# A change to a kernel

A Trainium2 kernel in raw Bass. Each change is traced through the code before it is run; then its result is given, and at the end why.

## The inputs

From the reference program:

~~~python
D_MODEL = 1024
BATCH = 1
SEQ = 512
DEPTH = 2
MIX_WIDTH = 2 * D_MODEL
HEAD_DIM = 64
BLOCK = 128
SWA_HEADS = (MIX_WIDTH // 4) // HEAD_DIM
SWA_KV_HEADS = SWA_HEADS // 4
SWA_WINDOW = 128
FOX_HEADS = (MIX_WIDTH // 4) // HEAD_DIM
SSM_HEAD_DIM = 64
SSM_HEADS = (MIX_WIDTH // 2) // SSM_HEAD_DIM
SSM_GROUPS = 2
SSM_STATE = 128
SSM_CONV = 4
SSM_CHUNK = 128
MEM_TOKENS = 256
MEM_HEADS = 4
MEM_HEAD_DIM = D_MODEL // MEM_HEADS
ROPE_THETA = 10000.0
EPS = 1e-6
NEG_INF = -1e30
SWA_W = SWA_HEADS * HEAD_DIM
SWA_KV_W = SWA_KV_HEADS * HEAD_DIM
FOX_W = FOX_HEADS * HEAD_DIM
SSM_W = SSM_HEADS * SSM_HEAD_DIM
SSM_BC_W = SSM_GROUPS * SSM_STATE
SSM_CONV_W = SSM_W + 2 * SSM_BC_W
IN_SPLITS = (SWA_W, SWA_KV_W, SWA_KV_W, SWA_W,
             FOX_W, FOX_W, FOX_W, FOX_HEADS, FOX_W,
             SSM_W, SSM_CONV_W, SSM_HEADS)
IN_W = SWA_W + 2 * SWA_KV_W + SWA_W + 4 * FOX_W + FOX_HEADS + SSM_W + SSM_CONV_W + SSM_HEADS
GRID_W = 64
CTX_LEN = 256
NA_HEADS = 6
def setup_inputs(seed=0):
    out = dict(first_inputs(seed))
    for name, value in second_inputs(seed + 1).items():
        if name != "x":
            out[name + "_2"] = value
    return out
def setup_inputs(seed=0):
    import zlib
    import numpy as np
    out = dict(_drawn_inputs(seed))
    spreads = {}
    factors = {'swa_sinks': 8.0,
     'ssm_norm_w': 2.934,
     'norm_xq_w': 8.0,
     'norm_mem_w': 8.0,
     'ctx_2': 2.879,
     'na_q_norm_2': 8.0,
     'na_k_norm_2': 8.0,
     'na_rpb_2': 6.704,
     'hg_norm_2': 2.961}
    for name, (base, spread) in spreads.items():
        noise = np.random.default_rng([zlib.crc32(name.encode()), seed]).standard_normal(out[name].shape)
        drawn = base * np.exp(spread * noise) if base else spread * noise
        out[name] = jnp.asarray(drawn.astype(out[name].dtype))
    for name, factor in factors.items():
        out[name] = (out[name] * factor).astype(out[name].dtype)
    return out
~~~

## The kernel

This version passes the check below. Parts that the changes do not touch are left out, as marked.

~~~python
import concourse.bass as bass
from concourse import mybir
from contextlib import ExitStack
import numpy as np
P = 128
D_MODEL, SEQ, DEPTH, MEM, CTX = 1024, 512, 2, 256, 256
KT = D_MODEL // P
ALL = SEQ + CTX
HD = 64
EPS = 1e-6
NEG = -1e30
GRID, NA_COLS, RPB_ROWS = 64, 16, 15
# ... lines 13 to 35 left out
def build(nc, names, out):
    f32 = mybir.dt.float32
    ALU, ACT, AX = mybir.AluOpType, mybir.ActivationFunctionType, mybir.AxisListType
    T = SEQ
    ctx = ExitStack()
    with ctx:
# ... lines 42 to 44 left out
        h_sb = sb("h_sb", KT * ALL)
# ... lines 46 to 57 left out
        cond = sb("cond", 256)
# ... lines 59 to 65 left out
        sums = nc.dram_tensor("sums", (SEQ, D_MODEL), f32).ap()
        tokens = nc.dram_tensor("tokens", (ALL, D_MODEL), f32).ap()
        banks = [ctx.enter_context(nc.psum_tensor(f"bank{i}", [P, 512], f32)) for i in range(6)]
# ... lines 69 to 108 left out
        spread_read = sem("spread_read")
# ... lines 110 to 125 left out
        full_for_act, full_for_dve = sem("full_for_act"), sem("full_for_dve")
        freed_by_act, freed_by_dve = sem("freed_by_act"), sem("freed_by_dve")
        act_step, dve_step = sem("act_step"), sem("dve_step")
# ... lines 129 to 138 left out
        act_output = sem("act_output")
# ... lines 140 to 142 left out
        UNITS = {"swa": 10, "fox": 17, "ssm": 20, "mod": 48, "out1": 16, "mem": 32,
# ... lines 144 to 155 left out
        def place_units():
            left, used, places = {n: n - RING for n in range(RING)}, {}, []
            for _, l, phase in ORDER:
# ... lines 159 to 186 left out
            def link(self, ins, s=None, wait=True):
                s = s or self.step
                self.done[s.name] = self.done.get(s.name, 0) + 1
                ins.then_inc(s, 1)
                if wait:
                    self.eng.wait_ge(s, self.done[s.name])
# ... lines 193 to 232 left out
        def mem_units():
            q, k, v = tiles(0, 8, T), tiles(4096, 8, MEM), tiles(6144, 2, D_MODEL)
# ... lines 235 to 246 left out
        first_gate = [sum(UNITS[p] for _, m, p in ORDER[:ORDER.index((2, l, "hgrn")) + 1]) - GATE_UNITS for l in range(DEPTH)]
# ... lines 248 to 275 left out
        def _(sp):
# ... lines 277 to 284 left out
            for blk, l, phase in ORDER:
# ... lines 286 to 289 left out
                for n in range(UNITS[phase]):
                    if phase == "na" and n == 6:
# ... lines 292 to 294 left out
                        sp.dma_start(work[:, RPB_AT:RPB_AT + RPB_WIDTH], names["bias"][l]).then_inc(table_in, 16)
# ... lines 296 to 303 left out
                    slot, _, earlier = places[unit]
# ... lines 305 to 319 left out
        FD, FD2, CHUNKS, HEADS = slice(32, 48), slice(96, 112), SEQ // P, 16
        SUM_BANKS = (0, 1, 6)
        xbc = tiles(0, 12, T)
        xs_tok, b_tok = tiles(6144, CHUNKS, D_MODEL), tiles(10240, 8, P)
        prev = h_sb[:, 0:3072].rearrange("p (c n) -> p c n", c=3)
        xs_dec = h_sb[:, 3072:4096].rearrange("p (r n) -> p r n", r=2)
        e_off = h_sb[:, 4096:5120].rearrange("p (r n) -> p r n", r=2)
        diff = h_sb[:, 5120:6144].rearrange("p (r n) -> p r n", r=2)
# ... lines 328 to 334 left out
        tok = small[:, 0:192]
# ... lines 336 to 343 left out
        EARLY_GROUPS = 4
# ... lines 345 to 347 left out
        SPANS = (slice(0, T), slice(T, ALL))
# ... lines 349 to 415 left out
        def mod_row(g):
            return (e_off, diff)[g // 2][:, g % 2, :] if g < 4 else mod_rows[g % 4]
# ... lines 418 to 462 left out
        h_tok = tiles(0, 6, D_MODEL)
# ... lines 464 to 490 left out
        sums_tok = h_tok[:, 0:CHUNKS, :]
        def spread_of(both, q):
            return [] if both and q < N_QUADS - 1 else [(n, spread[n if both else 2 * q + n]) for n in range(2)]
        def pe_second(pe, me, claim, freed, all_read, mm, weights, project, project_tokens, quarter_squares, add_quarters, attention, unit):
            def project2(b, src, reader="act", fresh=False, parts=range(2)):
                for s in parts:
                    claim(b + s, reader)
                w = weights()
# ... lines 499 to 506 left out
            def tokens2(b, src, grid=None):
                claim(b, "act")
                claim(b + 1, "act")
                w = weights()
# ... lines 511 to 639 left out
            def out2(l, head_sums):
                early, held = (0, 1, 2, 3, 4, 6), []
                of = lambda n, s: banks[2 * n + s][:, 0:(T, CTX)[s]]
                for n in range(2):
                    for s in parts_of(l):
                        claim(2 * n + s, "dve")
                    held.append(weights())
# ... lines 647 to 667 left out
            def experts(both):
                n_tok = 6 if both else 4
                w = weights()
# ... lines 671 to 733 left out
                def transpose_one_hots(q):
                    for n in [*(n for n, _ in spread_of(both, q)), *[2] * both]:
# ... lines 736 to 750 left out
                def expert_pass(what, operand, rounds, reader, between=None):
                    base = first_bank[what]
                    groups = slot_groups(both)
                    for r in range(rounds):
                        w = []
                        for g, (bank, wide, members) in enumerate(groups):
                            if r == 0:
                                claim(base + bank, None)
                            while len(w) <= members[-1]:
                                w.append(weights(2))
# ... lines 761 to 774 left out
                        next(at["scatter"], None)
# ... lines 776 to 784 left out
                def transpose_hidden():
                    for n, (m, _, _) in enumerate(slot_groups(both)):
# ... lines 787 to 793 left out
                at = {"scatter": iter(())}
# ... lines 795 to 824 left out
                if not both:
                    for _ in at["scatter"]:
# ... lines 827 to 839 left out
                for f in range(KT):
# ... lines 841 to 845 left out
                    for j in range(CHUNKS):
                        ins = mm(banks[b][:, j * P:(j + 1) * P], sums_tok[:, j, fs], ident, False, j == CHUNKS - 1)
                    ins.then_inc(full_for_dve, 1)
            def second_layer(l):
# ... lines 850 to 862 left out
                for n in range(9):
# ... lines 864 to 867 left out
                    if n == 3 and not need_ctx(l):
                        for _ in range(KT):
# ... lines 870 to 876 left out
                def conv_inputs():
                    for n in range(6):
                        w = weights()
# ... lines 880 to 904 left out
        def act_second(act, me, A, bank_full, evacuate, squares, quarters, deviations, logs, attention):
            def await_input():
                act.wait_ge(act_input, me.nth(act_input))
            def norms(l, shift, both=True, fresh=True):
                if not fresh:
                    for _ in range(KT // 2):
# ... lines 911 to 920 left out
                for s in range(1 + both):
                    for k in range(KT):
                        await_input()
                        o = h[:, k, SPANS[s]]
                        if s == both and k == KT - 1:
                            me.link(A(o, o, ACT.Identity, bias=modc(l, shift, k, s)))
                            me.notify(operand_ready)
                        else:
                            me.link(A(o, o, ACT.Identity, bias=modc(l, shift, k, s)), operand_ready, wait=False)
# ... lines 930 to 937 left out
            def gate_logs(d):
                if d == 0:
                    await_input()
                    me.link(A(lbv[:, 6:12], lbv[:, 0:6], ACT.Abs))
                    me.link(A(lbv[:, 6:12], lbv[:, 6:12], ACT.Exp, scale=-1.0))
                    me.link(A(lbv[:, 6:12], lbv[:, 6:12], ACT.Ln, bias=1.0))
# ... lines 944 to 946 left out
                me.link(A(e, e, ACT.Exp, scale=-1.0))
                me.link(A(e, e, ACT.Ln, bias=1.0), act_output, wait=False)
            def gate_keys(d):
                for n in range(3):
# ... lines 951 to 953 left out
                    me.link(A(e, e, ACT.Exp, scale=-1.0))
                    me.link(A(e, e, ACT.Ln, bias=1.0), act_output, wait=False)
# ... lines 956 to 960 left out
            def key_exponentials(i):
# ... lines 962 to 964 left out
                for c in range(N_CH):
                    cs = slice(c * P, (c + 1) * P)
                    me.link(A(k_exp[:, cs], keys_log[:, cs], ACT.Exp, bias=ends[:, c:c + 1], scale=-1.0),
                            key_exp_ready if c == N_CH - 1 else None, wait=False)
            def key_tile(l, i):
                p, d = PASSES[i]
                w = slice(0, width(l))
                me.link(A(key_tiles[i % 2][:, w], hg_z[:, 3 * d + p, w], ACT.Exp), wait=False)
            def query_exponentials(l, i):
                p, d = PASSES[i]
                w = slice(0, width(l))
                me.link(A(q_exp(l, i)[:, w], hg_a[d][:, p, w], ACT.Exp), wait=False)
                me.link(A(last_decs[i % 2], chunk_ends(p, d), ACT.Exp), act_output, wait=False)
            def level_exponentials(l, i, n):
# ... lines 979 to 982 left out
                me.link(A(v, v, ACT.Exp), level_exp if i and n < POOL_LEVELS else act_output, wait=False)
            def hgrn(l):
                w, hn = slice(0, width(l)), head_norm_at(l)
                def pair_out():
                    bank_full()
                    for s in parts_of(l):
                        me.link(A(acc_o[:, SPANS[s]], banks[4 + s][:, 0:(T, CTX)[s]], ACT.Copy), freed_by_act,
                                wait=s == parts_of(l)[-1])
                    me.link(A(hn[:, w], acc_o[:, w], ACT.Square), squares_ready, wait=False)
                def head_deviations():
                    for s in parts_of(l):
                        bank_full()
                        me.link(A(hn[:, SPANS[s]], banks[6 + s][:, 0:(T, CTX)[s]], ACT.Ln, scale=1.0 / HD, bias=EPS),
                                freed_by_act, wait=s == parts_of(l)[-1])
                    me.link(A(hn[:, w], hn[:, w], ACT.Exp, scale=-0.5), root_ready, wait=False)
# ... lines 998 to 1001 left out
                def top_out(i, ci):
# ... lines 1003 to 1008 left out
                    for n, (_, m, early, late) in enumerate(blocks):
                        rows, cols = slice(early, early + m), slice(late, late + m)
                        me.link(A(of_tile[rows, :, cols], of_bank[rows, :, cols], ACT.Copy),
# ... lines 1012 to 1014 left out
                for i in range(len(PASSES)):
                    for ci in range(N_CH):
# ... lines 1017 to 1020 left out
                        if ci == 0 and i in (2, 4):
                            pair_out()
# ... lines 1023 to 1036 left out
                pair_out()
                head_deviations()
            def experts(both):
# ... lines 1040 to 1042 left out
                for n in range(2 * n_tok):
                    j, g = n // 2, n % 2
                    if n == 2:
                        await_input()
                        me.link(A(aff[:, 0:n_tok * 16], aff[:, 0:n_tok * 16], ACT.Exp), act_output)
# ... lines 1048 to 1051 left out
                def gathered_out(q):
                    for n in range(6 if both else 4):
                        bank_full()
# ... lines 1055 to 1066 left out
                def gate_out(q):
                    for m, _, _ in slot_groups(both):
                        bank_full()
                        me.link(A(hidden[m], banks[first_bank["gate", q] + m][:, :], ACT.Silu), freed_by_act)
                        me.notify(act_output)
                def hidden_out():
                    for n, (m, _, _) in enumerate(slot_groups(both)):
# ... lines 1074 to 1080 left out
                def down_out(q, half):
                    cols = slice(half * 512, half * 512 + 512)
                    for m, _, _ in slot_groups(both):
                        o = out_c[:, q, cols] if m == 2 else out_e[:, 2 * q + m, cols]
# ... lines 1085 to 1100 left out
            def second_layer(l):
                logs()
                norms(l, 0, True, l == 0)
                def head_deviations(n):
                    w = slice(0, width(l) if n < 3 else ALL)
                    for s in head_parts(l, n):
                        bank_full()
                        me.link(A(head_sq[n][:, SPANS[s]], banks[4 + s][:, 0:(T, CTX)[s]], ACT.Ln, scale=1.0 / HD,
                                  bias=EPS), freed_by_act, wait=SPANS[s].stop == w.stop)
                    me.link(A(head_sq[n][:, w], head_sq[n][:, w], ACT.Exp, scale=-0.5), root_ready, wait=False)
# ... lines 1111 to 1159 left out
        def dve_second(dve, me, V, bank_full, await_, norm, attention):
# ... lines 1161 to 1169 left out
            def add_gated(l, gate, order, both):
                for n in range(KT):
                    for s in range(1 + both):
                        bank_full()
# ... lines 1174 to 1203 left out
            def head_norms(l):
# ... lines 1205 to 1214 left out
                for n in range(6):
                    for s in head_parts(l, n):
                        t = (na_q if n < 3 else na_k)[:, n % 3, SPANS[s]]
                        tmp, turned = acc_o[:, SPANS[s]], rstd[:, SPANS[s]]
                        bank_full()
# ... lines 1220 to 1234 left out
            def gates(l):
# ... lines 1236 to 1240 left out
                await_(act_output)
# ... lines 1242 to 1249 left out
                for d in range(2):
                    if d:
                        await_(act_output)
# ... lines 1253 to 1261 left out
                    for n in range(3):
                        t = b[:, n, :]
                        await_(act_output)
# ... lines 1265 to 1273 left out
            def hgrn(l):
# ... lines 1275 to 1277 left out
                def level(i, n):
                    await_(act_output)
                    me.link(late_queries(V, l, i, n), scaled_ready if n == 6 else None, wait=False)
                def queries(i):
                    await_(act_output)
# ... lines 1283 to 1296 left out
                for i, (p, d) in enumerate(PASSES):
# ... lines 1298 to 1300 left out
                    for ci in range(N_CH):
                        c, last = FLOW[d][ci], ci == N_CH - 1
                        first = me.done.get(product_done.name, 0) + 1
                        for k, b in enumerate((0, 2, 1, 3)):
                            if not wanted(l, c):
                                break
                            bank_full()
# ... lines 1308 to 1323 left out
                        if not wanted(l, c):
                            bank_full()
# ... lines 1326 to 1335 left out
            def choose(both):
                me.link(V.memset(left, -1.0))
                bank_full()
# ... lines 1339 to 1344 left out
                await_(act_output)
# ... lines 1346 to 1348 left out
                for s in range(1 + both):
                    rows = CTX_ROWS if s else slice(0, 16)
                    bank_full()
# ... lines 1352 to 1360 left out
                bank_full()
# ... lines 1362 to 1370 left out
            def chosen_tokens(q, both):
                n = 2 + both
                bank_full()
# ... lines 1374 to 1385 left out
            def experts(l, both):
# ... lines 1387 to 1392 left out
                def scattered(q):
                    for f in range(KT):
                        bank_full()
# ... lines 1396 to 1401 left out
                earlier = iter(())
                for q in range(N_QUADS):
                    if q + 1 < N_QUADS:
                        chosen_tokens(q + 1, both)
                    for _ in range(3):
                        next(earlier, None)
                    for m, _, _ in slot_groups(both):
                        await_(act_output)
                        bank_full()
# ... lines 1411 to 1414 left out
                    for _ in range(3):
                        next(earlier, None)
# ... lines 1417 to 1420 left out
                    for _ in earlier:
# ... lines 1422 to 1424 left out
                for _ in earlier:
                    pass
                if both:
                    for s in (1, 0):
                        for n in range(KT):
                            bank_full()
# ... lines 1431 to 1457 left out
        def _(pool):
# ... lines 1459 to 1463 left out
            for n in range(CHUNKS):
                V.dma_start(sums[n * P:(n + 1) * P, :], zeros).then_inc(zeros_stored, 16)
            pool.wait_ge(zeros_stored, 16 * CHUNKS)
# ... lines 1467 to 1530 left out
        def _(pe):
# ... lines 1532 to 1548 left out
            def mm(o, a, b, first, last):
                return nc.tensor.matmul(o, a, b, start=first, stop=last, skip_group_check=True)
            def weights(kt=KT):
                n = unit[0]
                unit[0] += 1
                slot, use, _ = places[n]
                pe.wait_ge(w_loaded[slot], 16 * use)
                return room(slot).rearrange("p (k n) -> p k n", k=kt)
            def project(b, rhs, n, reader="act", some=(0,), pieces=1, freer=None, fresh=False):
                if 0 in some:
                    claim(b, freer or reader)
                for piece in some:
                    w = weights()
# ... lines 1562 to 1570 left out
            def project_tokens(b, lhs, n, reader="act"):
                claim(b, reader)
                w = weights()
# ... lines 1574 to 1591 left out
            def in_pieces(n_units, per, rhs, lhs=None, token_major=()):
                for n in range(n_units):
                    b = 2 + n % 2
                    claim(b, None)
                    w = weights()
                    for piece in range(per):
                        if n in token_major:
                            steps = [(j, k) for j in range(CHUNKS * piece // per, CHUNKS * (piece + 1) // per)
# ... lines 1600 to 1613 left out
            def attention(units, scores_in, turned, beside=None, out_banks=(6, 7)):
# ... lines 1615 to 1617 left out
                for i in range(len(us) + 2):
# ... lines 1619 to 1633 left out
                    if beside is not None:
                        next(beside, None)
# ... lines 1636 to 1651 left out
                    if beside is not None:
                        next(beside, None)
# ... lines 1654 to 1672 left out
                for _ in beside or ():
                    pass
            def first_layer(l):
# ... lines 1676 to 1679 left out
                projected = {}
                for n in range(10):
                    if 2 <= n < 7:
                        pe.wait_ge(freed_by_act, projected[n - 2])
                        claim(4 + n % 2, "dve")
                        mm(banks[4 + n % 2][:, :], cst(C_ROT1), flat((n - 2) * T, T), True, True).then_inc(full_for_dve, 1)
                    if n == 5:
                        project_tokens(n % 4, htok, CHUNKS)
                    else:
                        project(n % 4, hk, T, fresh=n == 0)
                    projected[n] = freed["act"]
                if l == 0:
                    pe.wait_ge(rest_in, 32)
                pe.wait_ge(operand_ready, me.nth(operand_ready))
                attention(swa_units(l), scores_in, turned, in_pieces(17, 2, hk, htok, range(9, 13)))
                all_read("act")
                pe.wait_ge(operand_ready, me.nth(operand_ready))
                attention(fox_units(l), scores_in, turned, in_pieces(8, 4, hk))
                for n in range(12):
                    project(n % 4, hk, T, freer="raw")
                id16 = const[FD, C_IDENT + 32:C_IDENT + 48]
                claim(4, "dve")
                for c in range(CHUNKS):
                    cs = slice(c * P, (c + 1) * P)
                    mm(banks[4][:, c * 16:c * 16 + 16], gates[FD, cs], id16, True, True)
                    mm(banks[4][:, 64 + c * 16:80 + c * 16], acs[FD, cs], id16, True, True)
                    ins = mm(banks[4][:, 128 + c * 16:144 + c * 16],
                             acs[FD, (c + 1) * P - 1:(c + 1) * P].to_broadcast([16, P]), id16, True, True)
                ins.then_inc(full_for_dve, 1)
                def mod_unit(n):
                    if n == 35:
                        add_mod_rows(1)
# ... lines 1712 to 1723 stand in the diff
                def add_mod_rows(q):
                    for _ in range(4):
                        pe.wait_ge(mod_rows_ready, me.nth(mod_rows_ready))
                    if q == 2:
                        claim(7, "act")
                    for j in range(4):
                        ins = mm(banks[7][32 * j:32 * j + 32, :], cst(C_PICK + 4 - 2 * q, 32), mod_row(4 * q + j), q == 0, q == 2)
                    if q == 2:
# ... lines 1732 to 1740 stand in the diff
                        b = (2 * c + g) % 4
                        claim(b, "dve")
                        for j in range(4):
# ... lines 1744 to 1749 stand in the diff
                        ins = nc.tensor.transpose(banks[g][:, c * P:(c + 1) * P],
                                                  xbc[:, 8 + g, c * P:(c + 1) * P], ident)
                    ins.then_inc(full_for_act, 1)
                for g in range(2):
                    b = (0, 3)[g]
                    claim(b, "dve")
                    for c in range(CHUNKS):
                        cs = slice(c * P, (c + 1) * P)
                        ins = mm(banks[b][:, cs], xbc[:, 8 + g, cs], xbc[:, 10 + g, cs], True, True)
                    ins.then_inc(full_for_dve, 1)
                all_read("act")
                for c in range(CHUNKS - 1):
                    for g in range(2):
                        pe.wait_ge(operand_ready, me.nth(operand_ready))
# ... lines 1764 to 1770 stand in the diff
                    if hh >= HEADS:
                        return
                    b, rows = SUM_BANKS[hh % 3], (FD, FD2)[hh % 2]
                    claim(b, None)
                    one = const[rows, C_IDENT + rows.start + hh:C_IDENT + rows.start + hh + 1]
                    mm(banks[b][:, :], one.to_broadcast([16, P]), acs[rows, :], True, True).then_inc(full_for_act, 1)
# ... lines 1777 to 1787 stand in the diff
                    claim(b, "dve")
                    for c in range(CHUNKS):
                        for earlier in range(1 + (c > 0)):
                            for hh in (2 * t, 2 * t + 1):
                                rows = slice(hh % 2 * 64, hh % 2 * 64 + 64)
                                cs, hs = slice(c * P, (c + 1) * P), slice(hh * 64, hh * 64 + 64)
                                if earlier:
                                    ins = mm(banks[b][rows, cs], prev[:, c - 1, hs], c_off[hh % 4][:, cs], False, True)
                                else:
                                    ins = mm(banks[b][rows, cs], xs_tok[:, c, hs], m_dec[hh % 4][:, cs], True, c == 0)
                    ins.then_inc(full_for_dve, 1)
                add_mod_rows(2)
                hm = lambda k: h[:, k, T:ALL]
                yk = lambda k: y[:, k, :]
                for n in range(4):
                    if n == 2:
                        quarter_squares(6, hk, T)
                    if n == 3:
                        add_quarters(6, T)
                    project(n, yk, T, "dve", (0,), 2)
                pe.wait_ge(mod_rows_ready, me.nth(mod_rows_ready))
                claim(4, "dve")
                for n in range(4):
                    ins = nc.tensor.transpose(banks[4][:, n * P:(n + 1) * P], mod_sums[:, n * P:(n + 1) * P], ident)
                ins.then_inc(full_for_dve, 1)
                for n in range(4):
                    project(n, yk, T, "dve", (1,), 2, fresh=n == 0)
                quarter_squares(4, hm, MEM)
                for n in range(4):
                    if n == 1:
                        add_quarters(4, MEM)
                    project(n, yk, T, "dve", (0, 1), 2)
# ... lines 1820 to 1836 left out
            pe_second(pe, me, claim, freed, all_read, mm, weights, project, project_tokens, quarter_squares, add_quarters, attention, unit)
        @block.scalar
        def _(act):
            me = Engine(act, act_step)
            A = nc.scalar.activation
            def bank_full():
                act.wait_ge(full_for_act, me.nth(full_for_act))
            def evacuate(o, i, func=ACT.Copy, **kw):
                bank_full()
# ... lines 1846 to 1855 left out
            def quarters(b, n, at=0):
                bank_full()
                me.link(A(quarter_sums[:, at:at + n], banks[b][:, 0:n], ACT.Copy), freed_by_act)
                me.notify(quarters_ready)
            def deviations(b, o, copies):
                bank_full()
                me.link(A(o, banks[b][:, 0:o.shape[-1]], ACT.Ln, scale=1.0 / (D_MODEL * copies), bias=EPS))
                me.link(A(o, o, ACT.Exp, scale=-0.5), root_ready, wait=False)
            def attention(units, scores_in, turned, project_out=None, n_beside=0, per=1):
                us = list(units)
                turn = 0
                for i in range(len(us) + 1):
                    if i < len(us):
                        u = us[i]
                        for s, sub in enumerate(u["subs"]):
# ... lines 1871 to 1873 left out
                            if "sink" in sub:
                                A(sinkp[:, j:j + 1], par1(u["l"], A_SINK + sub["sink"]), ACT.Exp, bias=nmax[:, j:j + 1])
                            raw = u["freer"] == "exp"
                            me.link(A(at, banks[s][:, 0:u["nk"]] if raw else at, ACT.Exp, bias=nmax[:, j:j + 1],
# ... lines 1878 to 1890 left out
            def fox_inputs(l, n):
                bank = banks[2 + n % 2]
                if n == 0:
                    bank_full()
                    me.link(A(gates[0:72, :], bank[0:72, :], ACT.Identity, bias=par1(l, A_GATE, rows=slice(0, 72))), freed_by_act)
                    me.link(A(gtmp[0:72, :], gates[0:72, :], ACT.Abs))
                    me.link(A(gtmp[0:72, :], gtmp[0:72, :], ACT.Exp, scale=-1.0))
                    me.link(A(a_neg, par1(l, A_ALOG, rows=FD), ACT.Exp))
                    me.link(A(gtmp[0:72, :], gtmp[0:72, :], ACT.Ln, bias=1.0), act_output, wait=False)
# ... lines 1900 to 1908 left out
            def first_layer(l):
# ... lines 1910 to 1920 left out
                if l == 0:
                    act.wait_ge(params_in, 16)
                    act.wait_ge(rest_in, 32)
                me.link(A(cond[:, :].rearrange("p (k s) -> p k s", k=KT)[:, :, 0:2],
                          par2(l, B_COND, 16).rearrange("p (k s) -> p k s", k=KT), ACT.Silu), cond_ready, wait=False)
                attention(swa_units(l), scores_in, turned, lambda n: fox_inputs(l, n), 17, 1)
                if l == 0:
                    act.wait_ge(zeros_stored, 16 * CHUNKS)
                attention(fox_units(l), scores_in, turned,
                          lambda n: evacuate(y[:, 8 + n, :], banks[2 + n % 2][:, :], ACT.Silu), 8, 2)
                def convolved(n):
                    act.wait_ge(act_input, me.nth(act_input))
                    me.link(A(xbc[:, n, :], prob[:, n % 2 * ALL:n % 2 * ALL + T], ACT.Silu,
                              bias=par1(l, A_CONVB + n)), act_output, wait=False)
                for n in range(12):
                    bank_full()
                    if n == 0:
                        act.wait_ge(act_input, me.nth(act_input))
                    at = n % 2 * (T + 4) + 3
                    me.link(A(cpad[:, at:at + T], banks[n % 4][:, :], ACT.Copy), raw_ready, wait=False)
                    if n:
                        convolved(n - 1)
                convolved(11)
                def mod_rows_out(g):
                    bank_full()
                    me.link(A(mod_row(g), banks[mod_bank(g)][:, :], ACT.Copy), freed_by_act)
                    me.notify(mod_rows_ready)
                for g in range(2):
                    mod_rows_out(g)
                for g in range(2):
                    evacuate(b_tok[:, g * 4:g * 4 + 4, :], banks[g][:, :].rearrange("p (c n) -> p c n", c=4))
                act.wait_ge(act_input, me.nth(act_input))
# ... lines 1953 to 1973 stand in the diff
                me.notify(mod_rows_ready)
                act.wait_ge(act_input, me.nth(act_input))
                logs()
                squares(h[:, :, 0:T], y[:, 8:16, :])
                quarters(6, T)
                deviations(6, rstd[:, 0:T], 32)
                squares(h[:, :, T:ALL], x[:, :, T:ALL])
                quarters(4, MEM)
                deviations(4, rstd[:, T:ALL], 32)
                squares(h[:, :, 0:T], x[:, :, 0:T], fresh=True)
                for n in range(8):
                    evacuate(flat(4096 + n * MEM, MEM), banks[n % 4][:, 0:MEM])
                quarters(5, T)
                for n in range(8):
                    if n == 1:
                        deviations(5, rstd[:, 0:T], 32)
                    evacuate(tiles(6144, 2, D_MODEL)[:, :, n * P:(n + 1) * P],
                             banks[n % 4][:, 0:MEM].rearrange("p (j n) -> p j n", j=2))
                for n in range(8):
                    evacuate(flat(n * T, T), banks[n % 4][:, :], scale=(D_MODEL // 4) ** -0.5)
                attention(mem_units(), scores_in, turned)
            for l in range(DEPTH):
                first_layer(l)
            act_second(act, me, A, bank_full, evacuate, squares, quarters, deviations, logs, attention)
        @block.vector
        def _(dve):
            me = Engine(dve, dve_step)
            V = nc.vector
            def bank_full():
                dve.wait_ge(full_for_dve, me.nth(full_for_dve))
            def await_(s):
                dve.wait_ge(s, me.nth(s))
# ... lines 2006 to 2011 left out
            def attention(units, scores_in, between=None, beside=None, beside_at=(), out_banks=(6, 7)):
# ... lines 2013 to 2015 left out
                for i in range(len(us) + 2):
                    while beside_at and beside_at[0] < i:
                        beside_at.pop(0)
                        next(beside)
                    if i < len(us):
                        u = us[i]
                        nk, j = u["nk"], 2 * (i % 2)
                        for s, sub in enumerate(u["subs"]):
                            bank_full()
# ... lines 2025 to 2059 left out
                    if i >= 2 and us[i - 2]["closes"]:
                        u = us[i - 2]
                        bank_full()
# ... lines 2063 to 2072 left out
                    if between is not None and i >= 5:
                        next(between, None)
                for _ in beside or ():
                    pass
            def first_layer(l):
# ... lines 2078 to 2081 left out
                for n in range(5):
                    at = flat(n * T if n < 4 else 2048, T)
                    bank_full()
# ... lines 2085 to 2092 left out
                def decays():
                    await_(act_output)
# ... lines 2095 to 2106 left out
                    for n in range(CHUNKS):
# ... lines 2108 to 2117 left out
                for n in range(12):
                    await_(raw_ready)
                    if n >= 2:
                        await_(act_output)
# ... lines 2122 to 2129 left out
                await_(act_output)
                await_(act_output)
                me.notify(operand_ready)
                bank_full()
                me.link(V.tensor_copy(tok, banks[4][:, 0:192]), freed_by_dve)
                me.link(V.tensor_tensor(w_st, tok[:, 128:192], tok[:, 64:128], ALU.subtract))
                me.link(V.tensor_copy(chunk_decay, tok[:, 128:192]), act_input, wait=False)
# ... lines 2137 to 2141 left out
                for c in range(CHUNKS):
                    for g in range(2):
                        bank_full()
                        me.link(V.tensor_tensor(by_head(xs_tok[:, c, g * T:(g + 1) * T]), by_head(banks[(2 * c + g) % 4][:, :]),
                                                per_head(tok, c, g), ALU.mult), freed_by_dve, wait=False)
                lower = cst(C_LOWER).rearrange("p (a n) -> p a n", a=1).to_broadcast([P, 4, P])
                for g in range(2):
                    bank_full()
                    me.link(V.tensor_tensor(cbm[:, g, :].rearrange("p (c n) -> p c n", c=4),
                                            banks[(0, 3)[g]][:, :].rearrange("p (c n) -> p c n", c=4), lower,
                                            ALU.mult), freed_by_dve)
                await_(act_output)
                dve.wait_ge(freed_by_dve, me.done["freed_by_dve"])
                me.link(V.tensor_scalar(tok[:, 0:64], tok[:, 64:128], -1.0, None, ALU.mult), wait=False)
                def decayed(n):
                    c, g = n // 2, n % 2
                    me.link(V.tensor_tensor(by_head(xs_dec[:, n % 2, :]), by_head(xs_tok[:, c, g * T:(g + 1) * T]),
                                            per_head(w_st, c, g), ALU.mult), operand_ready, wait=False)
                decayed(0)
                decayed(1)
                for n in range(6):
                    c, g = n // 2, n % 2
                    bank_full()
                    s = prev[:, c, g * T:(g + 1) * T]
                    if c == 0:
                        me.link(V.tensor_copy(s, banks[1 + g][:, :]), freed_by_dve)
                    else:
                        me.link(V.tensor_tensor(by_head(s), by_head(prev[:, c - 1, g * T:(g + 1) * T]),
                                                per_head(chunk_decay, c, g), ALU.mult))
                        me.link(V.tensor_tensor(s, s, banks[1 + g][:, :], ALU.add), freed_by_dve)
                    if n + 2 < 6:
                        decayed(n + 2)
                def pair_out(t):
                    bank_full()
                    me.link(V.scalar_tensor_tensor(out=gtmp, in0=xbc[:, t, :], scalar=par1(l, A_SKIP + t),
                                                   in1=banks[4 + t % 2][:, :], op0=ALU.mult, op1=ALU.add), freed_by_dve)
                    me.link(V.tensor_tensor(y[:, 8 + t, :], y[:, 8 + t, :], gtmp, ALU.mult))
                chunked = lambda v: v.rearrange("p (c n) -> p c n", c=CHUNKS)
                acs_tok = lambda hh: tok[:, 64:128].rearrange("p (c e) -> p c e", c=CHUNKS)[:, :, hh:hh + 1].to_broadcast(
                    [P, CHUNKS, P])
# ... lines 2182 to 2199 stand in the diff
                bank_full()
                by_unit = banks[4][:, :].rearrange("p (n j r) -> p j n r", n=4, j=4)
                for q in range(3):
                    me.link(V.tensor_tensor(modv[l][:, 32 * q:32 * q + 32].rearrange("p (j n s) -> p j n s", j=4, n=4),
                                            by_unit[:, :, :, 2 * q:2 * q + 2],
                                            par2(l, B_MOD + 16 * q, 16).rearrange("p (j n s) -> p j n s", j=4, n=4).to_broadcast(
                                                [P, 4, 4, 2]), ALU.add), freed_by_dve if q == 2 else None)
                def added(n):
                    bank_full()
                    me.link(V.tensor_tensor(x[:, n, 0:T], x[:, n, 0:T], banks[n % 4][:, :], ALU.add), freed_by_dve)
                    if n % 2:
                        me.notify(act_input)
                for n in range(4):
                    added(n)
                norm(h[:, :, T:ALL], x[:, :, T:ALL], lambda k: par1(l, A_MEM + k), slice(T, ALL))
                me.notify(memory_read)
                for n in range(4, 8):
                    added(n)
                norm(h[:, :, 0:T], x[:, :, 0:T], lambda k: par1(l, A_XQ + k), slice(0, T))
                attention(mem_units(), scores_in)
                me.notify(operand_ready)
                for n in range(KT):
                    added(n)
            me.link(V.memset(cond[:, :], 0.0))
            me.link(V.memset(zero_col, 0.0))
            for n in range(4):
                dve.wait_ge(x_in[n], 16)
            dve.wait_ge(params_in, 16)
            for l in range(DEPTH):
                first_layer(l)
            dve_second(dve, me, V, bank_full, await_, norm, attention)
        stack.close()
# ... lines 2232 to 2302 left out
        p[64:72, A_GATE] = a["b_forget"][l]
        p[32:48, A_GATE] = a["dt_bias"][l]
        p[32:48, A_ALOG] = a["a_log"][l]
        p[:, A_FINAL:A_FINAL + 8] = columns(a["final_norm_w"])
        base = DEPTH * N_PAR1 + l * N_PAR2
        p = out[:, base:base + N_PAR2]
        p[:, B_MOD:B_MOD + 48] = columns(a["b_mod_2"][l])
        p[:, B_N1:B_N1 + 8] = columns(a["norm1_w_2"][l])
        p[:, B_N2:B_N2 + 8] = columns(a["norm2_w_2"][l])
        p[:, B_QN] = np.tile(a["na_q_norm_2"][l], 2)
        p[:, B_KN] = np.tile(a["na_k_norm_2"][l], 2)
        p[:, B_HGN] = np.tile(a["hg_norm_2"][l], 2)
        p[:, B_LB:B_LB + 12] = a["hg_lb_logits_2"].reshape(12, P).T
        p[:, B_CONV:B_CONV + 6] = a["conv_w_2"][l].reshape(3, 2, P).transpose(2, 1, 0).reshape(P, 6)
        p[:, B_COND:B_COND + 16:2] = columns(a["c_2"][0])
        p[:, B_COND + 1:B_COND + 16:2] = columns(a["c_ctx_2"])
    return out
def in_rows(w):
    return w.reshape(4, 2, P, 512).transpose(0, 2, 1, 3).reshape(4, P, 1024)
def units_of(w):
    k, n = w.shape[0] // (KT * P), w.shape[1] // P
    return w.reshape(k, KT, P, n, P).transpose(3, 0, 2, 1, 4).reshape(n * k, P, KT * P)
def first_stream(a, l):
    w = a["w_in"][l]
    at = np.cumsum([0, 512, 128, 128, 512, 512, 512, 512, 8, 512, 1024, 1536, 16])
    q_a, k_a, v_a, g_a, q_b, k_b, v_b, f_b, g_b, z, xbc, dt = (w[:, at[i]:at[i + 1]] for i in range(12))
    def paired(m):
        return m.reshape(-1, 2, 4, HD).transpose(0, 2, 1, 3).reshape(-1, 512)
    narrow = np.zeros((D_MODEL, P), w.dtype)
    narrow[:, 0:8] = f_b
    narrow[:, 32:48] = dt
    narrow[:, 64:72] = f_b
    wo = a["w_out"][l].copy()
# ... lines 2336 to 2342 stand in the diff
    q, k, v, hq, hf, hb, hi, hgate, b, c, u = (w[:, at[i]:at[i + 1]] for i in range(11))
    out = [units_of(np.concatenate([q, k, v, *(m[:, t * P:(t + 1) * P] for t in range(2) for m in (c, u, b)), hf, hb, hq, hi, hgate], axis=1)),
           units_of(a["w_out_2"][l])]
    router = np.zeros((D_MODEL, P), w.dtype)
    router[:, 0:N_EXPERTS] = a["w_router_2"][l]
    out.append(units_of(router))
    def in_columns(w):
        return w.reshape(2, 2, P, 2, 512).transpose(3, 0, 2, 1, 4).reshape(4, P, 1024)
    def quad(name, q, shape):
        of = [shape(a[name][l, 4 * q + e]) for e in range(4)]
        return [of[e][r:r + 1] for r in range(4) for e in range(4)]
    n_quads = N_EXPERTS // 4
    out += quad("w_exp_gate_2", 0, in_rows)
    for q in range(n_quads):
        out += quad("w_exp_up_2", q, in_rows)
        if q + 1 < n_quads:
            out += quad("w_exp_gate_2", q + 1, in_rows)
        out += quad("w_exp_down_2", q, in_columns)
    return out
def bias_windows(rpb):
    rows = np.arange(SEQ // GRID)
    heads = []
    for hh in range(NA_HEADS):
        for block, first, last in ((0, 0, 2), (1, 0, 3), (3, 2, 4)):
            qc = block * NA_COLS + np.arange(NA_COLS)
            kc = np.arange(first * NA_COLS, last * NA_COLS)
            start = np.clip(qc - NA_COLS // 2, 0, GRID - NA_COLS)[:, None]
            inside = (kc >= start) & (kc < start + NA_COLS)
            up = rows[None, :] - rows[:, None] + len(rows) - 1
            across = np.clip(kc[None, :] - qc[:, None] + NA_COLS - 1, 0, 2 * NA_COLS - 2)
            win = rpb[hh][up[:, None, :, None], across[None, :, None, :]]
            win = np.where(inside[None, :, None, :], win, np.float32(NEG))
            win = win.reshape(P, len(rows), last - first, NA_COLS).transpose(0, 2, 1, 3)
            heads.append(win.reshape(P, -1))
    return np.concatenate(heads, axis=1).astype(np.float32)
def layout(inputs):
# ... lines 2379 to 2384 left out
    return {
# ... lines 2386 to 2391 left out
        "bias": np.stack([bias_windows(a["na_rpb_2"][l]) for l in range(DEPTH)]),
        "stream": np.concatenate(stream),
    }
def kernel(**inputs):
# ... lines 2396 to 2399 left out
    places = {n[3:]: nc.dram_tensor(n, v.shape, mybir.dt.float32, kind="ExternalInput").ap()
              for n, v in arrays.items()}
    out = nc.dram_tensor("out", (D_MODEL, SEQ), mybir.dt.float32, kind="ExternalOutput").ap()
# ... lines 2403 to 2405 left out
~~~

## The check

Each version is built for the chip and then run in the instruction-level simulator with its race detector on. The run must end, and the outputs must be finite and agree with the reference within bounds. A version can fail by a data race, a semaphore race, a deadlock, NaN or inf, wrong values, a read of memory that it has not written, or a refusal by the build. The simulator fills memory that was never written with NaN and refuses most reads of bytes that still belong to an earlier tile.

## Change 1, to the kernel above

~~~diff
--- before.py
+++ after.py
@@ -1712,12 +1712,12 @@
                     b = mod_bank(n // 4)
                     if n % 4 == 0:
                         claim(b, "act")
-                    w = weights(2)
-                    for j in range(2):
-                        k = n % 4 * 2 + j
+                    w = weights()
+                    for k in range(KT):
                         g = slice(32 * (k % 4), 32 * (k % 4) + 32)
-                        ins = mm(banks[b][g, :], cond[:, 32 * k:32 * k + 32], w[:, j, :], k < 4, k >= 4)
-                        if j == 0:
+                        ins = mm(banks[b][g, n % 4 * P:(n % 4 + 1) * P], cond[:, 32 * k:32 * k + 32], w[:, k, :],
+                                 k < 4, k >= 4)
+                        if k == 0:
                             ins.then_inc(w_turn, 1)
                     if n % 4 == 3:
                         ins.then_inc(full_for_act, 1)
@@ -1732,9 +1732,7 @@
                         ins.then_inc(full_for_act, 1)
                 pe.wait_ge(cond_ready, me.nth(cond_ready))
                 claim(7, None)
-                for n in range(8):
-                    mod_unit(n)
-                early_units = iter(range(8, 4 * EARLY_GROUPS))
+                early_units = iter(range(4 * EARLY_GROUPS))
                 pe.wait_ge(operand_ready, me.nth(operand_ready))
                 for c in range(CHUNKS):
                     for g in range(2):
@@ -1744,6 +1742,7 @@
                             ins = nc.tensor.transpose(banks[b][:, j * P:(j + 1) * P],
                                                       xbc[:, 4 * g + j, c * P:(c + 1) * P], ident)
                         ins.then_inc(full_for_dve, 1)
+                        mod_unit(next(early_units))
                 for g in range(2):
                     claim(g, "act")
                     for c in range(CHUNKS):
@@ -1764,7 +1763,7 @@
                         claim(1 + g, "dve")
                         mm(banks[1 + g][:, :], b_tok[:, g * CHUNKS + c, :], xs_dec[:, (2 * c + g) % 2, :],
                            True, True).then_inc(full_for_dve, 1)
-                        for _ in range(2 if c == 0 else 1):
+                        for _ in range(2 if (c, g) in ((0, 0), (CHUNKS - 2, 1)) else 1):
                             mod_unit(next(early_units))
                 add_mod_rows(0)
                 def broadcast_sums(hh):
@@ -1777,11 +1776,11 @@
                 for hh in range(2):
                     broadcast_sums(hh)
                 for t in range(HEADS // 2):
-                    for n in range(4):
-                        mod_unit(4 * EARLY_GROUPS + 4 * t + n)
                     pe.wait_ge(spread_read, HEADS * l + 2 * t + 1)
                     for half in range(2):
                         broadcast_sums(2 * t + 2 + half)
+                    for n in range(4):
+                        mod_unit(4 * EARLY_GROUPS + 4 * t + n)
                     for half in range(2):
                         pe.wait_ge(operand_ready, me.nth(operand_ready))
                     b = 4 + t % 2
@@ -1953,21 +1952,18 @@
                 me.link(A(small[:, 192:320], small[:, 192:320], ACT.Exp), act_output, wait=False)
                 for g in range(2, EARLY_GROUPS):
                     mod_rows_out(g)
-                def spread_exponential(hh):
-                    if hh >= HEADS:
-                        return
-                    if hh >= 2 and hh % 2 == 0:
-                        mod_rows_out(EARLY_GROUPS + hh // 2 - 1)
-                    bank_full()
-                    me.link(A(e_off[:, hh % 2, P:T], banks[SUM_BANKS[hh % 3]][:, P:T], ACT.Exp), act_output, wait=False)
-                spread_exponential(0)
-                for hh in range(HEADS):
-                    spread_exponential(hh + 1)
-                    act.wait_ge(spread_read, HEADS * l + hh + 1)
-                    for c in range(CHUNKS):
-                        v = diff[:, hh % 2, c * P:(c + 1) * P]
-                        me.link(A(v, v, ACT.Exp, bias=tok[:, c * 16 + hh:c * 16 + hh + 1]),
-                                act_output if c == CHUNKS - 1 else None, wait=False)
+                for t in range(HEADS // 2):
+                    for hh in (2 * t, 2 * t + 1):
+                        bank_full()
+                        me.link(A(e_off[:, hh % 2, P:T], banks[SUM_BANKS[hh % 3]][:, P:T], ACT.Exp), act_output, wait=False)
+                    if t:
+                        mod_rows_out(EARLY_GROUPS + t - 1)
+                    for hh in (2 * t, 2 * t + 1):
+                        act.wait_ge(spread_read, HEADS * l + hh + 1)
+                        for c in range(CHUNKS):
+                            v = diff[:, hh % 2, c * P:(c + 1) * P]
+                            me.link(A(v, v, ACT.Exp, bias=tok[:, c * 16 + hh:c * 16 + hh + 1]),
+                                    act_output if c == CHUNKS - 1 else None, wait=False)
                 mod_rows_out(EARLY_GROUPS + HEADS // 2 - 1)
                 bank_full()
                 me.link(A(mod_sums, banks[7][:, :], ACT.Copy), freed_by_act)
@@ -2182,18 +2178,18 @@
                 def decay_keyed(hh):
                     await_(act_output)
                     me.link(V.tensor_tensor(m_dec[hh % 4], diff[:, hh % 2, :], cbm[:, hh // 8, :], ALU.mult), operand_ready)
-                for hh in range(HEADS + 1):
-                    if hh < HEADS:
+                for t in range(HEADS // 2):
+                    for hh in (2 * t, 2 * t + 1):
                         r, g = hh % 2, hh // 8
                         await_(act_output)
+                        me.link(V.tensor_tensor(chunked(diff[:, r, :]), chunked(banks[SUM_BANKS[hh % 3]][:, :]), acs_tok(hh),
+                                                ALU.min), spread_read, wait=False)
                         me.link(V.tensor_tensor(c_off[hh % 4][:, P:T], xbc[:, 10 + g, P:T], e_off[:, r, P:T], ALU.mult),
                                 wait=False)
-                        me.link(V.tensor_tensor(chunked(diff[:, r, :]), chunked(banks[SUM_BANKS[hh % 3]][:, :]), acs_tok(hh),
-                                                ALU.min), spread_read, wait=False)
-                    if hh:
-                        decay_keyed(hh - 1)
-                    if hh >= 3 and hh % 2:
-                        pair_out((hh - 3) // 2)
+                    if t:
+                        pair_out(t - 1)
+                    for hh in (2 * t, 2 * t + 1):
+                        decay_keyed(hh)
                 pair_out(7)
                 me.notify(act_input)
                 norm(y[:, 8:16, :], y[:, 8:16, :], lambda k: par1(l, A_SSM + k), slice(0, T))
@@ -2336,7 +2332,7 @@
     wo[0:512] = a["w_out"][l][0:512].reshape(2, 4, HD, -1).transpose(1, 0, 2, 3).reshape(512, -1)
     cols = np.concatenate([paired(q_a), k_a, v_a, paired(g_a), narrow, q_b, k_b, v_b, g_b, z, xbc], axis=1)
     out1 = units_of(wo)[[0, 2, 4, 6, 1, 3, 5, 7, 8, 9, 10, 11, 12, 13, 14, 15]]
-    return [units_of(cols), np.concatenate([in_rows(a["w_mod_2"][l][:, g:g + 512]) for g in range(0, 6 * D_MODEL, 512)]), out1] + [units_of(a[n][l]) for n in ("w_mk", "w_mv", "w_mq", "w_mo")]
+    return [units_of(cols), units_of(a["w_mod_2"][l]), out1] + [units_of(a[n][l]) for n in ("w_mk", "w_mv", "w_mq", "w_mo")]
 def second_stream(a, l):
     w = a["w_in_2"][l]
     at = np.cumsum([0] + [384] * 8 + [256] * 3)
~~~

### Trace

1. Hunks in order.
- PE `mod_unit`: one `weights()` of 8 blocks instead of `weights(2)`. It writes a 128-column piece of `banks[mod_bank(n//4)]`, and `w_turn` is incremented at `k == 0`.
- PE before the transposes: the eight units are dropped and `early_units` becomes `range(16)`.
- PE transpose loop: one unit after each of 8 transpose groups.
- PE state loop: two units at (0,0) and (2,1), one elsewhere.
- PE head loop: the mod group moves after the two `broadcast_sums`.
- ACT head loop: works by pairs, with both `e_off` writes, then `mod_rows_out`, then the `diff` exponentials.
- DVE head loop: works by pairs. The `diff` minimum carrying `spread_read` now precedes the `c_off` product that reads `e_off`, and `pair_out(t-1)` precedes the decays.
- Host: `units_of(a["w_mod_2"][l])`.

2. Layout of the mod weights. `units_of` on (1024, 6144) gives k=1, n=48, so 48 units of [128, 1024], the same count as `"mod": 48`. Block k of unit n holds rows 128k.. and columns 128n... The new matmul puts it at columns `n % 4 * P` of group n//4, which are global columns 512(n//4)+128(n%4). The old layout gave the same 512 columns per group. This closes.

3. Does `start` for `k < 4` destroy earlier pieces? Unit 1, k=0 clears the written bits of quadrant 0 over the whole bank. The Trainium skill's PSUM page says that only bits are cleared, not data. Unit 0's sum in columns 0:128 was finished by its k=4, so it stays. Within a unit, k=0..3 start quadrants 0..3 and k=4..7 add to them. `w_turn` still rises once per unit, and at n%4==3 the `full_for_act` increment is on k=7, a different instruction. This closes.

4. Unit counts. The transpose loop takes 0..7. The state loop has (0,0) two, (0,1), (1,0), (1,1), (2,0) one each, and (2,1) two, which is 8 units, 8..15. All 16 are consumed before `add_mod_rows(0)`. Group 0 is full after (1,1) and group 1 after (3,1), both before the `b_tok` transposes. ACT takes groups 0 and 1 and then evacuates `b_tok`, in the same order. The definition of `mod_bank` is left out, so whether an early group's bank avoids banks 0..3 during the transposes cannot be decided from the printed lines.

5. Order of `full_for_act` in the head loop. PE gives b0, b1, b2, b3, group 4, b4, b5, group 5, ..., b14, b15, group 10, group 11. ACT takes b0, b1; b2, b3, group 4; b4, b5, group 5; at t=7 b14, b15, group 10; then group 11. They agree.

6. Could `add_mod_rows(1)` at n=35 block? PE is then at t=4 and needs the rows of group 7. ACT puts them out at its t=4 after b8 and b9, which PE issued at t=3. ACT's t=3 needs `spread_read` 8, from DVE t=3, whose `pair_out(2)` precedes only the decays and needs PE t=2. There is no cycle. Group 8 overwrites `mod_rows[0]` only after the unit-35 matmuls, which follow the reads of group 4's rows in PE order. This closes.

7. Sum banks. PE at t waits `spread_read` ≥ 16l+2t+1, then writes b(2t+2) and b(2t+3). Their banks were last used by heads 2t-1 and 2t, whose DVE reads are counts 2t and 2t+1. ACT's read of each precedes DVE's through `act_output`. This closes.

8. `c_off[hh % 4]`: head 2t reuses head 2t-4's buffer, read by PE pair t-2. DVE did `pair_out(t-2)` in iteration t-1, after that bank was full. The buffer reaches PE under the later `operand_ready` of `decay_keyed`, and DVE is in order. This closes. The `diff` buffers are rewritten only after `decay_keyed(hh-2)`, which is linked with its wait. This closes too.

9. `e_off[:, hh % 2, P:T]` has two slots. The DVE product `V.tensor_tensor(c_off[hh % 4][:, P:T], ..., e_off[:, r, P:T], ALU.mult)` reads it with `wait=False`. Does something hold ACT's next write until that read is done? Before the change, the product stood in front of the minimum that increments `spread_read`, so count hh+1 covered both. Now the increment comes first.

10. Slot 0, l=0: ACT at t=1 writes e_off(2). It has waited `spread_read` ≥ 2, given by the minimum of head 1, which follows the product of head 0 on DVE. The skill calls DVE strict FIFO, so the slot-0 read is covered.

11. Slot 1: ACT at t=1 writes e_off(3) over e_off(1). DVE order is min(0), product(0), min(1) with `spread_read` = 2, then product(1), which reads slot 1.
- ACT's strongest direct wait is `act.wait_ge(spread_read, HEADS * l + hh + 1)` with hh=1, which is 2. It is met before product(1) has finished, or even begun.
- The other wait is `bank_full()` for b3. PE issued b3 at its t=0 after `pe.wait_ge(spread_read, 1)` and before that iteration's two `operand_ready` waits, so it carries nothing later than min(0).
- `claim(b, None)` for bank 0 carries nothing of product(1).
- `link` with `wait=False` adds no wait, and `mod_rows_out(4)` stands after both `e_off` writes.

12. The decays of heads 0 and 1 come after product(1) on DVE, but they signal PE, whose b3 was already issued. So no chain leads from product(1) to the ACT write. ACT has four or more exponentials in between, which makes the product likely to finish first in time, but that is not an order. A middle trip is the same: at t=4 ACT writes e_off(9) after count 8, and product(7) is after that count. At t=7 e_off(15) against product(13) repeats it.

13. Could corrupted or stuck behaviour come sooner? The semaphore counts in steps 5 and 6 match, each semaphore here keeps one incrementing engine, and the values are right if the product wins in time. The unordered pair first appears at t=1 of layer 0.

14. Weighing: the layout, counts and PSUM accumulation close. The swap of the minimum and the product takes slot 1 of `e_off` out of what `spread_read` covers, and no other printed wait replaces it. The unseen `mod_bank` is a lesser doubt. The forecast is a data race between the DVE read of `e_off[:, 1]` and ACT's next exponential into it.

Verdict before the run: it fails with a data race (chance of passing: 10 in 100).

### Result

The version failed with a data race.

~~~text
RaceCondition: Single-core race (core 0)
WRITE(h_sb) without proper synchronization with prior op READ(h_sb) which is DVE instruction #404, but this WRITE is only synchronized with DVE instructions through #403.
Prior Instruction I-19441 : DVE TensorTensor out=[dt.float32@work_set+14976:[[15872, 128], [1, 384]]] in=[dt.float32@work_set+5248:[[15872, 128], [1, 384]], dt.float32@h_sb_set+4736:[[6144, 128], [1, 384]]] op=AluOpType.mult  update:S[dve_step]++1
Current Instruction I-15685 : ACT Activation wait:S[full_for_act]>=99 out=[dt.float32@h_sb_set+4736:[[6144, 128], [1, 384]]] in=[dt.float32@bank0_set+128:[[512, 128], [1, 384]], 0, 1, 0] func=ActivationFunctionType.Exp  update:S[act_output]++1
~~~

## Trying a fix

Step 11 found it. DVE #404 is product(1), reading `e_off` slot 1 at 4096+512+128 = 4736; the ACT write from bank0 is head 3's exponential. `spread_read` 2 covers only #403, min(1). The increment must follow the product, so only that swap is undone.

~~~diff
--- before.py
+++ after.py
@@ -2183,8 +2183,8 @@
                         r, g = hh % 2, hh // 8
                         await_(act_output)
+                        me.link(V.tensor_tensor(c_off[hh % 4][:, P:T], xbc[:, 10 + g, P:T], e_off[:, r, P:T], ALU.mult),
+                                wait=False)
                         me.link(V.tensor_tensor(chunked(diff[:, r, :]), chunked(banks[SUM_BANKS[hh % 3]][:, :]), acs_tok(hh),
                                                 ALU.min), spread_read, wait=False)
-                        me.link(V.tensor_tensor(c_off[hh % 4][:, P:T], xbc[:, 10 + g, P:T], e_off[:, r, P:T], ALU.mult),
-                                wait=False)
                     if t:
                         pair_out(t - 1)
~~~

With the product first, ACT's wait for `spread_read` 2t covers both `e_off` reads of pair t-1 before pair t overwrites them. No semaphore count or wait changes, and both operations already follow the same `act_output`, so no new cycle arises. The pairing and the moved mod units stay. What remains is a fault later in the run that the race hid, perhaps in the left-out `mod_bank` or the unit placement; the traced bank and buffer reuses hold. Chance of passing: 91 in 100.

The patched version passed the check.

The run confirms that the restored order ends the race and that the rest of the change passes the check; the patched version was not run on a chip. The patch cures the fault: `spread_read` again counts the `e_off` read. It gives up the minimum's place ahead of the product and keeps the pairing and the moved units. No other printed place shows the same slip.

## Why change 1 failed

The rule that decides comes from the code and the message: a semaphore on one DVE instruction covers that one and those before it, not the next. Before the change, the product stood in front of the minimum, so each count covered it. The Trainium skill's page "Trainium Architecture — The Big Picture" calls unsynced concurrent access to the same memory a real hazard, so the missing order is real on a chip too.

The trace in hindsight. Step 11 decided it, and step 10 rightly cleared slot 0. Step 4 left open whether `mod_bank`, whose definition is not printed, clashes with banks 0 to 3 during the transposes. The patched version keeps those lines and passes, which settles that doubt for the simulator, as it does the counts and bank reuse of steps 5 to 8. Of step 12's later trips, e_off(9) has the same `h_sb`, `xbc` and bank operands as e_off(3), and e_off(15) does not fit the message, since product(13) reads `xbc[:, 11, P:T]`; both follow from the same lines. No second fault showed.

To carry over. When two neighbouring `wait=False` instructions on one engine are swapped and the one that carries the semaphore now comes first, list every buffer that the other reads or writes. Check that the next conflicting access on another engine is still ordered after it, directly or through a chain of waits, by a count raised at or after that instruction.
